# A change to a kernel

A Trainium2 kernel in Tile. Each change is traced through the code before it is run; then its result is given, and at the end why.

## The inputs

From the reference program:

~~~python
D_MODEL = 2048
BATCH = 1
SEQ = 512
DEPTH = 1
CHUNK = 128
GM_WIDTH = D_MODEL // 4
GM_HEAD_DIM = 128
GM_HEADS = GM_WIDTH // GM_HEAD_DIM
ATT_WIDTH = D_MODEL // 4
ATT_HEAD_DIM = 64
ATT_HEADS = ATT_WIDTH // ATT_HEAD_DIM
ATT_KV_HEADS = ATT_HEADS // 4
KV_WIDTH = ATT_KV_HEADS * ATT_HEAD_DIM
WINDOW = 128
SSM_WIDTH = D_MODEL // 2
SSM_HEAD_DIM = 64
SSM_HEADS = SSM_WIDTH // SSM_HEAD_DIM
SSM_GROUPS = 2
SSM_STATE = 128
CONV_WIDTH = 4
BC_WIDTH = SSM_GROUPS * SSM_STATE
CONV_CH = SSM_WIDTH + 2 * BC_WIDTH
MIX_WIDTH = GM_WIDTH + ATT_WIDTH + SSM_WIDTH
IN_SIZES = (GM_WIDTH, GM_WIDTH, ATT_WIDTH, KV_WIDTH, KV_WIDTH, SSM_WIDTH, CONV_CH, SSM_HEADS)
IN_WIDTH = 2 * GM_WIDTH + ATT_WIDTH + 2 * KV_WIDTH + SSM_WIDTH + CONV_CH + SSM_HEADS
D_FF = 4 * D_MODEL
NEG_INF = -1e30
EPS = 1e-6
kernel_name = 'hybrid_gmlp_swa_ssd_parallel_heads'
_drawn_inputs = setup_inputs
def setup_inputs(seed: int = 0) -> dict:
    key = jax.random.key(seed)
    ks = jax.random.split(key, 26)
    L, D = DEPTH, D_MODEL
    def nrm(k, shape, scale):
        return jax.random.normal(k, shape, jnp.float32) * scale
    dt0 = jnp.exp(jax.random.uniform(ks[15], (L, SSM_HEADS), jnp.float32, np.log(1e-3), np.log(1e-1)))
    return {
        'x': nrm(ks[0], (BATCH, SEQ, D), 1.0),
        'c': nrm(ks[1], (BATCH, D), 1.0),
        'ada_w': nrm(ks[2], (L, D, 6 * D), 0.5 * D ** -0.5),
        'ada_b': nrm(ks[3], (L, 6 * D), 0.02),
        'norm1_g': 1.0 + nrm(ks[4], (L, D), 0.05),
        'w_in': nrm(ks[5], (L, D, IN_WIDTH), D ** -0.5),
        'gm_ln_g': 1.0 + nrm(ks[6], (L, GM_HEADS, GM_HEAD_DIM), 0.05),
        'gm_ln_b': nrm(ks[7], (L, GM_HEADS, GM_HEAD_DIM), 0.02),
        'gm_ws': nrm(ks[8], (L, GM_HEADS, CHUNK, CHUNK), CHUNK ** -0.5),
        'gm_bs': 1.0 + nrm(ks[9], (L, GM_HEADS, CHUNK), 0.05),
        'gm_norm_g': 1.0 + nrm(ks[10], (L, GM_WIDTH), 0.05),
        'attn_sinks': nrm(ks[11], (L, ATT_HEADS), 0.5),
        'attn_norm_g': 1.0 + nrm(ks[12], (L, ATT_WIDTH), 0.05),
        'conv_w': nrm(ks[13], (L, CONV_WIDTH, CONV_CH), CONV_WIDTH ** -0.5),
        'conv_b': nrm(ks[14], (L, CONV_CH), 0.02),
        'dt_bias': dt0 + jnp.log(-jnp.expm1(-dt0)),
        'a_log': jnp.log(jax.random.uniform(ks[16], (L, SSM_HEADS), jnp.float32, 1.0, 16.0)),
        'd_skip': 1.0 + nrm(ks[17], (L, SSM_HEADS), 0.1),
        'ssm_norm_g': 1.0 + nrm(ks[18], (L, SSM_WIDTH), 0.05),
        'w_out': nrm(ks[19], (L, MIX_WIDTH, D), MIX_WIDTH ** -0.5),
        'norm2_g': 1.0 + nrm(ks[20], (L, D), 0.05),
        'w_mlp1': nrm(ks[21], (L, D, D_FF), D ** -0.5),
        'w_mlp2': nrm(ks[22], (L, D_FF, D), D_FF ** -0.5),
        'final_norm_g': 1.0 + nrm(ks[23], (D,), 0.05),
    }
def setup_inputs(seed=0):
    import zlib
    import numpy as np
    out = dict(_drawn_inputs(seed))
    spreads = {}
    factors = {'norm1_g': 3.137,
     'gm_ln_g': 104.527,
     'gm_ln_b': 200.0,
     'gm_bs': 74.667,
     'gm_norm_g': 7.046,
     'attn_sinks': 31.707,
     'attn_norm_g': 8.0,
     'conv_b': 8.0,
     'd_skip': 116.938,
     'ssm_norm_g': 5.164,
     'norm2_g': 5.097}
    for name, (base, spread) in spreads.items():
        noise = np.random.default_rng([zlib.crc32(name.encode()), seed]).standard_normal(out[name].shape)
        drawn = base * np.exp(spread * noise) if base else spread * noise
        out[name] = __import__('jax').numpy.asarray(drawn.astype(out[name].dtype))
    for name, factor in factors.items():
        out[name] = (out[name] * factor).astype(out[name].dtype)
    return out
~~~

## The kernel

This version passes the check below. Parts that the changes do not touch are left out, as marked.

~~~python
from contextlib import ExitStack
import numpy as np
import concourse.bass as bass
import concourse.tile as tile
from concourse import mybir
from concourse.masks import make_identity
from concourse._compat import with_exitstack
F32 = mybir.dt.float32
F32R = mybir.dt.float32r
AF = mybir.ActivationFunctionType
ALU = mybir.AluOpType
AX = mybir.AxisListType
P = 128
D = 2048
T = 512
KT = D // P
FF = 4 * D
NFT = FF // P
NCH = T // P
HT = T // 2
KP = 4
NCK = NFT // (2 * KP)
GELU_C = 0.7978845608028654
GELU_A = 0.044715 ** 0.5
MASKED = -(2.0 ** 103)
OFF_U, OFF_VA, OFF_Q, OFF_K, OFF_VB, OFF_Z, OFF_X, OFF_DT = 0, 512, 1024, 1536, 1664, 1792, 2816, 4352
def _cols(start, n=P):
    return list(range(start, start + n))
def _q_cols(i):
    return _cols(OFF_Q + 64 * i, 64) + _cols(OFF_Q + 64 * (i + 4), 64)
FIRST = (4, 3)
SECOND = (_cols(OFF_X + 7 * P, 512), _cols(OFF_X + 11 * P) + _cols(OFF_Z, 384))
def w_in_plan():
    plan = [(_cols(OFF_VA, 256) + _cols(OFF_VB, 128), 1), (_cols(OFF_VA + 256, 256) + _cols(OFF_DT, 16), 1)]
    plan += [(_cols(OFF_Z + 3 * P), 4), (_cols(OFF_K), 4)]
    plan += [(_q_cols(i), 4) for i in range(4)]
    plan += [(_cols(OFF_U + P * i), 4) for i in range(4)]
    plan += [(_cols(OFF_Z + P * i), 4) for i in range(4, 8)]
    return plan
def _slots(sizes):
    at, o = {}, 0
    for k, n in sizes:
        at[k] = (o, n)
        o += n
    return at, o
PAR, PAR_N = _slots([("ada_b", 96), ("norm1_g", 16), ("norm2_g", 16), ("gm_ln_g", 4), ("gm_ln_b", 4),
                     ("gm_norm_g", 4), ("attn_norm_g", 4), ("conv_w", 48), ("conv_b", 12), ("d_skip", 8), ("ssm_norm_g", 8)])
ROW, ROW_N = _slots([("dt_bias", 16), ("a_log", 16), ("attn_sinks", 16), ("gm_bs", 512)])
def add_pieces(stream, sizes):
    offs = [0]
    for n in sizes:
        offs.append(offs[-1] + n * P)
    count = [0, {}]
    def up(n):
        for _ in range(n):
            stream.add(sizes[count[0]], offs[count[0]])
            count[0] += 1
    def up4(c):
        up(4 * len(range(max(7, 4 * c), 4 * c + 4)))
    def down(c):
        for q in range(4):
            for f in range(4 * c, 4 * c + 4):
                count[1][q, f] = offs[count[0]]
                count[0] += 1
    last = NFT // 4 - 1
    up(len(sizes) - 4 * (NFT - 7) - 4 * NFT)
    up4(0)
    up4(1)
    for c in range(last):
        if c + 2 <= last:
            up4(c + 2)
        down(c)
    down(last)
    return count[1]
def mix_rows():
    rows = []
    for i in range(4):
        rows += _cols(512 + 64 * i, 64) + _cols(512 + 64 * (i + 4), 64)
    return rows + _cols(0, 512) + _cols(1024, 1024)
class Stream:
    def __init__(self, tc, pool, dram, ahead, bufs):
        self.tc, self.nc, self.pool, self.dram, self.ahead, self.bufs = tc, tc.nc, pool, dram, ahead, bufs
        self.sizes, self.offs = [], []
        self.done, self.next, self.tiles, self.last = 0, 0, {}, None
    def add(self, n, off):
        self.sizes.append(n)
        self.offs.append(off)
    def load(self, i, pool, tag):
        n, o = self.sizes[i], self.offs[i]
        bufs = self.bufs[0] if tag == "w_raw" else 2
        raw = pool.tile([P, n], F32, tag=tag, bufs=bufs, name=f"{tag}_{i}")
        self.nc.sync.dma_start(raw, self.dram[o:o + P * n].rearrange("(p n) -> p n", p=P))
        return raw
    def emit(self, i):
        nc, n = self.nc, self.sizes[i]
        pool = self.early if i < 2 * KT and i % 2 else self.pool
        raw = self.load(i, pool, "w_raw")
        hi = pool.tile([P, n], F32R, tag="w_hi", bufs=self.bufs[1], name=f"w_hi{i}")
        lo = pool.tile([P, n], F32R, tag="w_lo", bufs=self.bufs[1], name=f"w_lo{i}")
        with self.tc.issue_after(self.split.ins):
            self.split = nc.scalar.copy(hi, raw)
        self.in_order(lambda: nc.vector.tensor_sub(lo, raw, hi.bitcast(F32)))
        self.tiles[i] = (hi, lo, raw)
    def in_order(self, make):
        with self.tc.issue_after(self.last.ins):
            self.last = make()
    def prefetch(self, upto):
        while self.done < min(upto, len(self.sizes)):
            if self.done < 4 * KT:
                self.emit(self.done)
            else:
                with self.tc.high_priority():
                    self.emit(self.done)
            self.done += 1
    def take(self):
        i = self.next
        self.next += 1
        self.prefetch(i + 1 + self.ahead)
        return self.tiles.pop(i)
@with_exitstack
def trunk_kernel(ctx: ExitStack, tc: tile.TileContext, a: dict, out: bass.AP):
    nc = tc.nc
    V, S, G, PE = nc.vector, nc.scalar, nc.gpsimd, nc.tensor
    dram = ctx.enter_context(tc.tile_pool(name="dram", bufs=1, space=bass.MemoryType.DRAM))
    keep = ctx.enter_context(tc.tile_pool(name="keep", bufs=1))
    work_scope = ExitStack()
    groups_scope = ExitStack()
    groups = groups_scope.enter_context(tc.tile_pool(name="groups", bufs=1, side="right"))
    pool = work_scope.enter_context(tc.tile_pool(name="main", bufs=1))
    psum = work_scope.enter_context(tc.tile_pool(name="psum", bufs=4, space=bass.MemoryType.PSUM))
    def mm_bank(name):
        return psum.tile([P, T], F32, tag="mm", bufs=3, name=name)
    def at_bank(name):
        return psum.tile([P, T], F32, tag="at", bufs=3, name=name)
    def aux_bank(name):
        return psum.tile([P, T], F32, tag="aux", bufs=2, name=name)
    def wide_banks(n, name):
        return [(mm_bank if i < 3 else at_bank if i < 6 else aux_bank)(f"{name}{i}") for i in range(n)]
    def tmp(name, n=T):
        return pool.tile([P, n], F32, tag="tmp", bufs=2, name=name)
    def tmp_b(name, n=T):
        return pool.tile([P, n], F32, tag="tmp_b", bufs=2, name=name)
    def group4(name):
        return groups.tile([P, 4, T], F32, tag="p8", bufs=5, name=name)
    def act_pair(name):
        return (pool.tile([P, T], F32R, tag="a_hi", bufs=KT, name=name + "_hi"),
                pool.tile([P, T], F32R, tag="a_lo", bufs=KT, name=name + "_lo"))
    c4 = pool.tile([8, 256], F32, tag="tmp_b", bufs=2, name="c4")
    c4t = pool.tile([8, 256], F32, tag="tmp_b", bufs=2, name="c4t")
    chi, clo = [pool.tile([8, 256], F32R, tag=x, bufs=KT, name="c" + x) for x in ("a_hi", "a_lo")]
    crow = keep.tile([P, D], F32, tag="crow", bufs=1, name="crow")
    identr = keep.tile([P, P], F32R, name="identr")
    ident = identr.bitcast(F32)
    par = keep.tile([P, PAR_N], F32, name="par")
    eye = tmp("eye", P)
    with tc.high_priority():
        nc.sync.dma_start(c4, a["c"].rearrange("(p n) -> p n", p=8))
        make_identity(nc, eye)
        S.activation(c4t, c4, AF.Tanh, scale=0.5)
# ... lines 160 to 174 left out
        ps = mm_bank("ps_warm")
        for _ in range(24):
            PE.matmul(ps[:, :256], lhsT=identr[:8], rhs=chi, start=True, stop=True)
    G.dma_start(par, a["par"])
    par = {k: par[:, o:o + n] for k, (o, n) in PAR.items()}
    adab, n1g = par["ada_b"], par["norm1_g"]
    ones = pool.tile([P, P], F32, name="ones")
    G.memset(ones, 1.0)
    tri = pool.tile([P, P], F32, name="tri")
    G.affine_select(tri, ones, pattern=[[1, P]], compare_op=ALU.is_ge, fill=0.0, base=0, channel_multiplier=-1)
    mod = keep.tile([P, 96], F32, name="mod")
    modh = pool.tile([P, 96], F32, name="modh")
    sec = [slice(KT * i, KT * (i + 1)) for i in range(6)]
    sh1, sc1, g1, sh2, sc2, g2 = [mod[:, x] for x in sec]
    def ada_dot(w, n, acc, i):
        sl = slice(i * 1024, i * 1024 + w.shape[-1])
        return V.scalar_tensor_tensor(w, w, 0.5, crow[:, sl], ALU.mult, ALU.mult, accum_out=acc[:, n:n + 1])
    ada_pool = None
    def ada_piece(n, whole=False):
        if whole or ada_pool:
            both = (ada_pool.tile([P, D], F32, tag="ada", bufs=4, name=f"ada{n}") if ada_pool else
                    groups.tile([P, D], F32, tag="p8", bufs=5, name=f"ada{n}"))
            nc.sync.dma_start(both, a["ada_w"][n])
        for i, acc in ((0, modh), (1, mod)):
            sl = slice(i * 1024, (i + 1) * 1024)
            if whole or ada_pool:
                t = both[:, sl]
            else:
                t = groups.tile([P, 1024], F32, tag="ada", bufs=2, name=f"ada{n}_{i}")
                nc.sync.dma_start(t, a["ada_w"][n][:, sl])
            ada_dot(t, n, acc, i)
    ada_todo = [KT * i + k for i in (2, 4, 3, 5) for k in range(KT)]
    ada_left = KT
    def ada_some(count=1):
        for _ in range(min(count, len(ada_todo) - ada_left)):
            n = ada_todo.pop(0)
            with tc.issue_after(ws.last.ins):
                ada_piece(n)
            x = slice(n, n + 1)
            if n // KT == 3:
                V.scalar_tensor_tensor(mod[:, x], mod[:, x], modh[:, x], adab[:, x], ALU.add, ALU.add)
            elif n % KT == KT - 1:
                x = sec[n // KT]
                V.tensor_add(mod[:, x], mod[:, x], modh[:, x])
                V.tensor_add(mod[:, x], mod[:, x], adab[:, x])
    ws = Stream(tc, pool, a["w"], 2, (3, 3))
    ws.split, ws.last = early_s, early
    early_scope = ExitStack()
    ws.early = early_scope.enter_context(tc.tile_pool(name="early", bufs=1))
    ws.ahead = 2
    w2_offs = add_pieces(ws, [n * kpp for _, n, kpp in a["pieces"]])
    def mms(ps, wh, wl, pair, first, last):
        PE.matmul(ps, lhsT=wh, rhs=pair[0], start=first, stop=False)
        PE.matmul(ps, lhsT=wh, rhs=pair[1], start=False, stop=False)
        PE.matmul(ps, lhsT=wl, rhs=pair[0], start=False, stop=last)
    def full_k(ps, act, nada, each=None):
        for k4 in range(0, KT, 4):
            wh, wl, _ = ws.take()
            for kk in range(4):
                k = k4 + kk
                mms(ps, wh[:, kk * P:(kk + 1) * P], wl[:, kk * P:(kk + 1) * P], act[k], k == 0, k == KT - 1)
            if k4 in nada:
                ada_some()
            if each:
                each()
    def wide_k(banks, widths, k, pair):
        raws, j = [], 0
        for n in widths:
            wh, wl, raw = ws.take()
            raws.append(raw)
            for i in range(n):
                sl = slice(i * P, (i + 1) * P)
                mms(banks[j], wh[:, sl], wl[:, sl], pair, k == 0, k == KT - 1)
                j += 1
        return raws
    def flat(x):
        return x.rearrange("p c t -> p (c t)")
    def chunks(x):
        return x.rearrange("p (c t) -> p c t", c=NCH)
    def sq_sum(src, acc, name, like=lambda x: x):
        if acc is None:
            acc = pool.tile([P, T], F32, tag="acc", bufs=2, name=name + "_a")
            S.activation(like(acc), src, AF.Square)
            return acc
        t = tmp_b(name + "_q")
        S.activation(like(t), src, AF.Square)
        V.tensor_add(acc, acc, t)
        return acc
    def newton(v, sums, r, t, width):
        V.tensor_scalar(v, sums, 1.0 / width, 1e-6, ALU.mult, ALU.add)
        S.activation(r, v, AF.Sqrt)
        V.reciprocal(r, r)
        V.tensor_mul(t, r, r)
        V.tensor_mul(t, t, v)
        V.tensor_scalar(t, t, -0.5, 1.5, ALU.mult, ALU.add)
        V.tensor_mul(r, r, t)
    def row_inv_rms(acc, width, name):
        ps = aux_bank("ps_" + name)
        for c in range(NCH):
            PE.matmul(ps[:, 2 * c:2 * c + 2], lhsT=acc[:, c * P:(c + 1) * P], rhs=ones[:, :2], start=True, stop=True)
        w = pool.tile([P, 3, NCH], F32, tag="st", bufs=2, name=name)
        v, r, t = w[:, 0], w[:, 1], w[:, 2]
        newton(v, ps[:, :2 * NCH].rearrange("p (c i) -> p c i", i=2)[:, :, 0], r, t, width)
        for c in range(NCH):
            PE.matmul(ps[:, c * P:(c + 1) * P], lhsT=r[:, c:c + 1].to_broadcast([P, P]), rhs=ident, start=True, stop=True)
        return ps
    def pair_of(src, scale, name, like=lambda x: x):
        pair = act_pair(name)
        S.activation(like(pair[0]), src, AF.Copy, scale=scale)
        V.scalar_tensor_tensor(like(pair[1]), src, scale, like(pair[0].bitcast(F32)), ALU.mult, ALU.subtract)
        return pair
    def norm_pair(src, r, scale, shift, name):
        pair = act_pair(name)
        t = tmp(name + "_t")
        V.scalar_tensor_tensor(t, src, scale, r, ALU.mult, ALU.mult)
        S.activation(pair[0], t, AF.Identity, bias=shift)
        V.scalar_tensor_tensor(pair[1], t, shift, pair[0].bitcast(F32), ALU.add, ALU.subtract)
        return pair
    def shift_part(acc, raw, col, k):
        if k == 0:
            V.tensor_scalar(acc, raw, col, None, ALU.mult)
        else:
            V.scalar_tensor_tensor(acc, raw, col, acc, ALU.mult, ALU.add)
    def shift_columns(acc, where, name):
        ps = aux_bank("ps_" + name)
        cols = where.tile([P, 7, 2], F32, name=name)
        for j in range(7):
            PE.matmul(ps[:, 2 * j:2 * j + 2], lhsT=acc[j // 4][:, j % 4 * P:(j % 4 + 1) * P], rhs=ones[:, :2],
                      start=True, stop=True)
        V.tensor_copy(cols, ps[:, :14].rearrange("p (j n) -> p j n", n=2))
        return cols
    xT = [group4(f"xT{i}") for i in range(4)]
    def x_tile(k):
        return xT[k // 4][:, k % 4]
    a1 = pool.tile([P, KT], F32, name="a1")
    b1 = pool.tile([P, KT], F32, name="b1")
    with tc.issue_after(early.ins):
        V.tensor_scalar(b1, adab[:, sec[1]], 1.0, None, ALU.add)
    banks = wide_banks(7, "ps_x")
    acc1 = None
    xn = 0
    for k in range(KT):
        while xn < min(KT, 1 + (k * 5 + 3) // 4):
            nc.sync.dma_start(x_tile(xn), a["xT"][xn])
            with tc.issue_after(ws.split.ins):
                sq = tmp_b(f"sq1_{xn}") if xn else pool.tile([P, T], F32, tag="acc", bufs=2, name="acc1")
# ... lines 321 to 325 left out
        w = ws.early.tile([P, D], F32, tag="ada", bufs=3, name=f"ada{KT + k}")
# ... lines 327 to 331 left out
        pair = act_pair(f"y{k}")
# ... lines 333 to 336 left out
        if k == 14:
            r1 = pool.tile([P, T], F32, tag="acc", bufs=2, name="r1")
            S.copy(r1, row_inv_rms(acc1, D, "n1"))
    early_scope.close()
    ws.ahead = 2
    mix_scope = ExitStack()
    mp = mix_scope.enter_context(tc.tile_pool(name="mixers", bufs=1))
    h = []
    def next_h():
        k = len(h)
        ada_piece(k, k % 2 == 0)
        V.scalar_tensor_tensor(sh1[:, k:k + 1], sh1[:, k:k + 1], modh[:, k:k + 1], adab[:, k:k + 1], ALU.add, ALU.add)
        h.append(norm_pair(x_tile(k), r1, a1[:, k:k + 1], sh1[:, k:k + 1], f"h{k}"))
    next_h()
    pre = []
    for j in range(7):
        t = mp.tile([P, T], F32, tag=("pT", "row", "dcy", "sc")[j // 2], bufs=2 if j < 6 else 1, name=f"pre{j}")
        S.copy(t, banks[j])
        pre.append(t)
    banks = wide_banks(8, "ps_y")
# ... lines 357 to 360 left out
    with tc.issue_after(ws.last.ins), tc.issue_after(ws.split.ins):
        convw = mp.tile([P, 12, 4], F32, name="convw")
        convb = mp.tile([P, 12], F32, name="convb")
# ... lines 364 to 366 left out
        brow = mp.tile([P, ROW_N], F32, name="brow")
# ... lines 368 to 377 left out
        G.affine_select(band, band, pattern=[[-1, 2 * P]], compare_op=ALU.is_ge, fill=MASKED, base=P, channel_multiplier=1)
        G.affine_select(band, band, pattern=[[1, 2 * P]], compare_op=ALU.is_ge, fill=MASKED, base=-1, channel_multiplier=-1)
        bandr = mp.tile([P, 4 * P], F32R, name="bandr")
# ... lines 381 to 383 left out
        wT = mp.tile([P, 4, P], F32, name="wT")
        S.dma_start(wT, a["gm_ws"].rearrange("h s t -> s h t"))
        V.tensor_mul(wT, wT, tri.unsqueeze(1).to_broadcast([P, 4, P]))
    def conv_silu(dst, src, i):
        acc = tmp(f"conv{i}")
        S.activation(acc, src, AF.Identity, bias=convb[:, i:i + 1], scale=convw[:, i, 3:4])
        for s in range(1, 4):
            V.scalar_tensor_tensor(acc[:, s:], src[:, :T - s], convw[:, i, 3 - s:4 - s], acc[:, s:], ALU.mult, ALU.add)
        S.activation(dst, acc, AF.Tanh)
        V.scalar_tensor_tensor(dst, dst, 1.0, acc, ALU.add, ALU.mult)
    def gelu2(dst, src, t):
        S.activation(t, src, AF.Square, scale=GELU_A)
        V.scalar_tensor_tensor(t, t, 1.0, src, ALU.add, ALU.mult)
        S.activation(t, t, AF.Tanh, scale=GELU_C)
        V.scalar_tensor_tensor(dst, t, 1.0, src, ALU.add, ALU.mult)
    def silu2(dst, src):
        S.activation(dst, src, AF.Tanh, scale=0.5)
        V.scalar_tensor_tensor(dst, dst, 1.0, src, ALU.add, ALU.mult)
    xs = [group4("xs0"), group4("xs1")]
    sz = group4("sz")
    bcT = [mp.tile([P, T], F32, tag="bc", bufs=4, name=f"bc{j}") for j in range(4)]
# ... lines 405 to 412 left out
    def fm_tile(name, nada=None):
        ps = mm_bank(name)
        full_k(ps, h, (4,) if nada is None else nada)
        return ps
    shw = [mp.tile([P, n * P], F32, tag="xdt", bufs=2, name=f"shw{i}") for i, n in enumerate(FIRST)]
    va = group4("va")
    vb = mp.tile([P, NCH, P], F32, name="vb")
    dt = mp.tile([P, NCH, 16], F32, name="dt")
    for g, n in ((0, 384), (1, 272)):
        banks = [(mm_bank if c < 2 else at_bank)(f"ps_tm{g}_{c}") for c in range(NCH)]
# ... lines 423 to 444 left out
    def first_xs():
        shb = shift_columns(shw, mp, "shb")
        for j in range(7):
            V.tensor_mul(pre[j], pre[j], r1)
            S.activation(pre[j], pre[j], AF.Identity, bias=shb[:, j, 0:1])
            conv_silu(xs[j // 4][:, j % 4], pre[j], j)
    ps = aux_bank("ps_rowsum")
    PE.matmul(ps, lhsT=ones, rhs=flat(wT), start=True, stop=True)
    for i in range(4):
        V.scalar_tensor_tensor(gb[:, i], ps[:, i * P:(i + 1) * P], lnb[:, i:i + 1], gb[:, i], ALU.mult, ALU.add)
    def c_steps():
        n = NCH * 16
        x = dt.rearrange("p c h -> p (c h)")
        e, s, s2, q, acs, etot, dec = [mp.tile([P, n], F32, name=x) for x in ("sp_e", "sp_s", "sp_s2", "sp_q", "acs", "etot", "dec")]
# ... lines 459 to 473 left out
        ps = aux_bank("ps_acs")
# ... lines 475 to 483 left out
        rows = mp.tile([n, P], F32, name="acs_rows")
        V.tensor_copy(rows, pt[:n, :P])
        scratch = dram.tile([n * P], F32, name="acs_dram")
# ... lines 487 to 489 left out
    def a_norm():
        st = mp.tile([P, 16, 6], F32, name="ln_st")
        mv = mp.tile([P, 16, 2], F32, name="ln_mv")
# ... lines 493 to 496 left out
        v, r, t = [mp.tile([P, 16], F32, name=x) for x in ("ln_v", "ln_r", "ln_t")]
# ... lines 498 to 510 left out
    def a_tile(i):
        return va[:, :, i * P:(i + 1) * P]
    def a_gate(i):
        ps = aux_bank(f"ps_gate{i}")
        for c in range(NCH):
            PE.matmul(ps[:, c * P:(c + 1) * P], lhsT=va[:, c, i * P:(i + 1) * P], rhs=wT[:, i], start=True, stop=True)
        V.scalar_tensor_tensor(a_tile(i), chunks(ps), lng[:, i:i + 1], gb[:, i].unsqueeze(1).to_broadcast([P, NCH, P]),
                               ALU.mult, ALU.add)
    state = [mp.tile([P, 8, 64], F32, name=f"state{g}") for g in range(2)]
    def c_unit(g, c):
# ... lines 521 to 525 left out
        xdt = mp.tile([P, 8, 64], F32, tag="xdt", bufs=2, name=f"xdt{g}_{c}")
# ... lines 527 to 529 left out
        cbm = mp.tile([P, P], F32, tag="cbm", bufs=1, name=f"cbm{g}_{c}")
        V.tensor_mul(cbm, pc[:, :P], tri)
        last = c == NCH - 1
        if not last:
            PE.transpose(pc[:, P:2 * P], bT[g][:, cs], ident)
            btok = mp.tile([P, P], F32, tag="btok", bufs=1, name=f"btok{g}_{c}")
            S.copy(btok, pc[:, P:2 * P])
            xdd = mp.tile([P, 8, 64], F32, tag="xdd", bufs=1, name=f"xdd{g}_{c}")
# ... lines 538 to 540 left out
        py = aux_bank(f"ps_y{g}_{c}")
        for q in range(2):
            row = mp.tile([P, 4, P], F32, tag="row", bufs=2, name=f"row{g}_{c}_{q}")
            o = (16 * c + 8 * g + 4 * q) * P
            nc.sync.dma_start(flat(row), acs_rows[o:o + 4 * P].partition_broadcast(P))
            m = mp.tile([P, 4, P], F32, tag="dcy", bufs=2, name=f"dcy{g}_{c}_{q}")
# ... lines 547 to 571 left out
    def b_unit(i, bp, qT, kT, po):
        pss = [at_bank(f"ps_s{i}_{bp}_{g}").rearrange("p (b j q) -> p b j q", b=2, j=2) for g in range(2)]
        sc = mp.tile([P, 2, 2, 2 * P], F32, tag="sc", bufs=1, name=f"sc{i}_{bp}")
        sm = mp.tile([P, 3, 4], F32, tag="sm", bufs=2, name=f"sm{i}_{bp}")
# ... lines 576 to 602 left out
        for bb in range(2):
            b = 2 * bp + bb
            ppt = at_bank(f"ps_pt{i}_{b}").rearrange("p (j g q) -> p j g q", j=2, g=2)
            pT = mp.tile([P, 2, 2, P], F32, tag="pT", bufs=2, name=f"pT{i}_{b}")
# ... lines 607 to 616 left out
    kT = mp.tile([P, T], F32, name="kT")
# ... lines 618 to 624 left out
    for i in range(4):
        qT = mp.tile([P, T], F32, tag="qT", bufs=2, name=f"qT{i}")
# ... lines 627 to 639 left out
        ps = fm_tile(f"ps_u{i}", ((0, 8), (0, 8), (4, 12), (8,))[i])
# ... lines 641 to 667 left out
    ada_pool = late_scope.enter_context(tc.tile_pool(name="late", bufs=1))
    x1 = []
    acc2 = None
    def x1_tile(n, ps):
        nonlocal acc2
        if n % 4 == 0:
            x1.append(group4(f"x1_{n // 4}"))
        dst = x1[n // 4][:, n % 4]
        xin = tmp(f"xin{n}")
        nc.sync.dma_start(xin, a["xT"][n])
        V.scalar_tensor_tensor(dst, ps, g1[:, n:n + 1], xin, ALU.mult, ALU.add)
        acc2 = sq_sum(dst, acc2, f"sq2_{n}")
    banks = [(at_bank if n < 3 else mm_bank)(f"ps_w{n}") for n in range(4)]
# ... lines 681 to 687 left out
    for n in range(4, KT):
        ps = mm_bank(f"ps_w{n}")
        full_k(ps, mix, (0, 8))
        x1_tile(n, ps)
    ada_some(len(ada_todo))
    ada_left = KT
    a2 = pool.tile([P, KT], F32, name="a2")
    V.scalar_tensor_tensor(a2, sc2, 1.0, par["norm2_g"], ALU.add, ALU.mult)
    ada_pool = None
    late_scope.close()
    mlp_scope = ExitStack()
    mlp = mlp_scope.enter_context(tc.tile_pool(name="mlp", bufs=1))
    shw = [mlp.tile([P, n * P], F32, name=f"shw2_{i}") for i, n in enumerate(FIRST)]
    banks = wide_banks(7, "ps_m")
    y2, h2 = [], []
    def next_y2():
        k = len(y2)
        if k < KT:
            y2.append(pair_of(x1[k // 4][:, k % 4], a2[:, k:k + 1], f"y2_{k}"))
    def next_h2():
        k = len(h2)
        if k < KT:
            h2.append(norm_pair(x1[k // 4][:, k % 4], r2, a2[:, k:k + 1], sh2[:, k:k + 1], f"h2_{k}"))
    for _ in range(2):
        next_y2()
    for k in range(KT):
        next_y2()
        if k == 3:
            r2 = pool.tile([P, T], F32, tag="acc", bufs=2, name="r2")
            S.copy(r2, row_inv_rms(acc2, D, "n2"))
        raws = wide_k(banks, FIRST, k, y2[k])
        for acc, raw in zip(shw, raws):
            shift_part(acc, raw, sh2[:, k:k + 1], k)
        ada_some()
        if k >= 3:
            next_h2()
    for _ in range(KT):
        next_h2()
    shb2 = shift_columns(shw, mlp, "shb2")
    ada_left = 0
    x1_dram = dram.tile([T, D], F32, name="x1_dram")
    x1_todo = [(q, t) for q in range(4) for t in range(NCH)]
    def x1_tokens():
        if not x1_todo:
            return
        q, t = x1_todo.pop(0)
        ts = slice(t * P, (t + 1) * P)
        ps = at_bank(f"ps_x1t{q}_{t}")
        for j in range(4):
            PE.transpose(ps[:, j * P:(j + 1) * P], x1[q][:, j, ts], ident)
        o = tmp_b(f"x1t{q}_{t}")
        S.copy(o, ps)
        nc.sync.dma_start(x1_dram[ts, q * T:(q + 1) * T], o)
    hid_dram = [dram.tile([7, P, 2, KP, HT], F32, name=f"hid_dram{c}") for c in range(NCK)]
    def relu2(dst, ps, cols):
        if cols is None:
            S.activation(dst, ps, AF.Relu)
        else:
            V.tensor_mul(dst, ps, r2)
            S.activation(dst, dst, AF.Relu, bias=cols)
        V.tensor_mul(dst, dst, dst)
    def halves(x, i):
        return x[:, i:i + 2].rearrange("p h t -> p (h t)")
    slot = {5: 0, 2: 1, 7: 2, 1: 3, 6: 4, 3: 5, 4: 6}
    bufs = {"raw": 7, "hs": 3, "hi": 4, "lo": 4}
    pools, count = {}, {}
    def w2_tile(tag, shape, dtype, name):
        i = count.get(tag, 0)
        count[tag] = i + 1
        t = f"{tag}{i % bufs[tag]}"
        pools.setdefault(t, pools["now"])
        return pools[t].tile(shape, dtype, tag=t, bufs=1, name=name)
    def raw_tile(name):
        return w2_tile("raw", [P, KP, T], F32, name)
    def raw_block(p, c, key):
        b = raw_tile(f"b{key}_{p}_{c}")
        for half in range(2):
            o = w2_offs[2 * p + int(key[1]) - 1, 8 * c + 4 * half + int(key[0]) - 1]
            w = bass.AP(a["w"].tensor, o, [[T, P], [2 * P * T, 2], [1, T]])
            nc.sync.dma_start(b[:, 2 * half:2 * half + 2], w)
        return b
    def order_of(p, c):
        return (2, 4, 1, 6, 3, 5, 7) if p and c == NCK - 1 else (2, 6, 4, 1, 3, 7, 5)
# ... lines 771 to 802 left out
    def factors():
        for p in range(2):
            for c in range(NCK):
                for m, raw in zip(order_of(p, c), right_factors(p, c)):
                    i = slot[m]
                    hs = w2_tile("hs", [P, 2, KP, HT], F32R, f"hs{p}_{c}_{i}")
                    nc.sync.dma_start(hs.bitcast(F32), hid_dram[c][i])
                    yield p, c, m, hs, raw
    def split(p, c, m, hs, raw):
        hi = w2_tile("hi", [P, KP, T], F32R, f"v_hi{p}_{c}_{m}")
        lo = w2_tile("lo", [P, KP, T], F32R, f"v_lo{p}_{c}_{m}")
        S.copy(hi, raw)
        V.tensor_sub(lo, raw, hi.bitcast(F32))
        return p, c, m, hs, hi, lo
    todo = factors()
    ahead = []
    x = None
    for n in range(NFT):
        if n == NFT - 2:
            groups_scope.close()
            edge = ctx.enter_context(tc.tile_pool(name="edge", bufs=1, side="right", reuse_waits="tile"))
            edge.tile([P, 120], F32, name="edge")
            pools["now"] = ctx.enter_context(tc.tile_pool(name="w2a", bufs=1, side="right", reuse_waits="tile"))
            ahead.append(split(*next(todo)))
            second = next(todo)
        if n < 7:
            ps, cols = banks[n], shb2[:, n, 0:1]
        else:
            ps, cols = mm_bank(f"ps_m{n}"), None
            full_k(ps, h2, (4, 12) if n == 7 else (4,), x1_tokens if n > 7 else None)
        if n % 2 == 0:
            x = mlp.tile([P, 7, HT], F32, tag="hx", bufs=2, name=f"hx{n // 2}")
            relu2(halves(x, 0), ps, cols)
            continue
        relu2(halves(x, 5), ps, cols)
# ... lines 838 to 842 left out
        hi = mlp.tile([P, 7, HT], F32R, tag="hx_hi", bufs=2, name=f"hx_hi{n // 2}")
        lo = mlp.tile([P, 7, HT], F32R, tag="hx_lo", bufs=2, name=f"hx_lo{n // 2}")
        S.copy(hi, x)
        V.tensor_sub(lo, x, hi.bitcast(F32))
        for part, y in enumerate((hi, lo)):
            nc.sync.dma_start(hid_dram[n // (2 * KP)][:, :, part, n // 2 % KP].rearrange("i p t -> p i t"), y.bitcast(F32))
    ada_some(len(ada_todo))
    mlp_scope.close()
    work_scope.close()
    pools["now"] = ctx.enter_context(tc.tile_pool(name="w2b", bufs=1, reuse_waits="tile"))
    psum = ctx.enter_context(tc.tile_pool(name="psum2", bufs=1, space=bass.MemoryType.PSUM, reuse_waits="tile"))
    rot = [psum.tile([P, T], F32, name=f"ps_rot{t}") for t in range(2)]
    kept = {m: [psum.tile([P, T], F32, name=f"ps_d{m}_{t}") for t in range(2)] for m in (1, 6, 7)}
    def product(ps, hs, hi, lo, t, first, last):
        ts = slice(t * P, (t + 1) * P)
        for k in range(KP):
            PE.matmul(ps, lhsT=hs[:, 0, k, ts], rhs=hi[:, k], start=(first and k == 0), stop=False)
            PE.matmul(ps, lhsT=hs[:, 1, k, ts], rhs=hi[:, k], start=False, stop=False)
        for k in range(KP):
            PE.matmul(ps, lhsT=hs[:, 0, k, ts], rhs=lo[:, k], start=False, stop=(last and k == KP - 1))
    ahead.append(split(*second))
    ahead.append(split(*next(todo)))
    late = ctx.enter_context(tc.tile_pool(name="late2", bufs=1, reuse_waits="tile"))
    st = keep.tile([P, NCH, 8], F32, name="fin")
    grow = late.tile([P, 4, T], F32, name="g2row")
    frow = keep.tile([P, 4, T], F32, tag="crow", bufs=1, name="frow")
    def sum_tile(name):
        return late.tile([P, 2, T], F32, tag="sum", bufs=10, name=name)
    def final_rows(h):
        for j in range(8):
            n = 8 * h + j
            PE.matmul(rot[j // 4][:, j % 4 * P:(j % 4 + 1) * P], lhsT=g2[:, n:n + 1].to_broadcast([P, P]), rhs=ident,
                      start=True, stop=True)
            if j % 4 == 3:
                S.copy(grow[:, n // 4], rot[j // 4])
        if h:
            nc.sync.dma_start(flat(frow), a["final_norm_g"].partition_broadcast(P))
    def add(d, s):
        V.tensor_add(d, d, s)
    def sub(d, s):
        V.tensor_sub(d, d, s)
    def add_ps(d, ps):
        for t in range(2):
            add(d[:, t], ps[t])
    def both(x):
        return x.unsqueeze(1).to_broadcast([P, 2, T])
    def x1_part(h, q):
        return x1_dram[2 * h * P:2 * (h + 1) * P, q * T:(q + 1) * T].rearrange("(t p) n -> p t n", p=P)
    x2 = {}
    def times_g2(q, d):
        V.tensor_mul(d, d, both(grow[:, q]))
    def times_norm(q, d):
        V.tensor_mul(d, d, both(frow[:, q]))
    def add_x1(h, q, d):
        G.dma_start(d, x1_part(h, q), accum_op=ALU.add)
    def squares(h, q, d, ts=(0, 1)):
        x2[h, q] = d
        for t in ts:
            y = late.tile([P, T], F32, tag="sq", bufs=2, name=f"fin_q{h}_{q}_{t}")
            S.activation(y, d[:, t], AF.Square, accum_out=st[:, 2 * h + t, q:q + 1])
    def first_half_steps(s):
        blocks = ((1, 0, s[2]), (1, 1, s[0]), (0, 0, s[4]), (0, 1, s[3]))
        for h, q, d in blocks:
            yield times_g2(q, d)
            add_x1(h, q, d)
        for h, q, d in blocks:
            squares(h, q, d)
            yield times_norm(q, d)
    def scales(h, ts):
        s = st[:, 2 * h:2 * h + 2][:, ts]
        v, r, n = s[:, :, 4], s[:, :, 5], s[:, :, 6]
        V.tensor_reduce(v, s[:, :, :4], AX.X, ALU.add)
        newton(v, v, r, n, D)
        return s[:, :, 5:6]
    def write_out(h, r, ts, qs):
        for q, e in qs:
            d = x2[h, q]
# ... lines 920 to 930 left out
    for i in range(2 * NCK * 7):
        p, c, m, hs, hi, lo = ahead.pop(0)
# ... lines 933 to 935 left out
        last, end = c == NCK - 1, p and c == NCK - 1
# ... lines 937 to 940 left out
        ps = kept.get(m, rot)
# ... lines 942 to 1013 left out
        elif m == 5:
# ... lines 1015 to 1020 left out
            for t in range(2):
                sub(sums[4][:, t], ps[t])
def _pieces(w, cols, kpp):
    k = w.shape[0] // P
    g = w[:, cols].reshape(k // kpp, kpp, P, len(cols)).transpose(0, 2, 1, 3)
    return [np.ascontiguousarray(p).reshape(-1) for p in g]
def _weights(w_in, w_out, w1, w2):
    parts, meta = [], []
    def add(w, cols, kpp):
        got = _pieces(w, cols, kpp)
        parts.extend(got)
        meta.extend(("w", len(cols), kpp) for _ in got)
    def add_wide(w, groups):
        for k in range(KT):
            for cols in groups:
                add(w[k * P:(k + 1) * P], cols, 1)
    add_wide(w_in, (_cols(OFF_X, 512), _cols(OFF_X + 512, 384)))
    add_wide(w_in, SECOND)
    for cols, kpp in w_in_plan():
# ... lines 1040 to 1042 left out
    for n in range(4, KT):
        add(w_out, _cols(n * P), 4)
    def up(c):
        for n in range(max(7, 4 * c), 4 * c + 4):
            add(w1, _cols(n * P), 4)
    def down(c):
        for q in range(4):
            for f in range(4 * c, 4 * c + 4):
                add(w2[f * P:(f + 1) * P], _cols(q * 512, 512), 1)
    add_wide(w1, (_cols(0, 512), _cols(512, 384)))
    last = NFT // 4 - 1
# ... lines 1054 to 1062 left out
def _column(v):
    return v.reshape(-1, P).T
# ... lines 1065 to 1085 left out
def build(arrays, meta):
    import concourse.bacc as bacc
    nc = bacc.Bacc("TRN2", target_bir_lowering=False, num_devices=1)
    aps = {k: nc.dram_tensor("in_" + k, v.shape, mybir.dt.from_np(v.dtype), kind="ExternalInput").ap()
           for k, v in arrays.items()}
    aps["pieces"] = meta
    out = nc.dram_tensor("out", (T, D), F32, kind="ExternalOutput").ap()
    with tile.TileContext(nc) as tc:
        trunk_kernel(tc, aps, out)
    return nc
def kernel(**inputs):
    from concourse.bass_utils import run_bass_kernel_spmd
    arrays, meta = layout(inputs)
    nc = build(arrays, meta)
    r = run_bass_kernel_spmd(nc, [{"in_" + k: v for k, v in arrays.items()}], core_ids=[0])
    return r.results[0]["out"].reshape(1, T, D)
~~~

## The check

Each version is built for the chip and then run in the instruction-level simulator with its race detector on. The run must end, and the outputs must be finite and agree with the reference within bounds. A version can fail by a data race, a semaphore race, a deadlock, NaN or inf, wrong values, a read of memory that it has not written, or a refusal by the build. The simulator fills memory that was never written with NaN and refuses most reads of bytes that still belong to an earlier tile. Tile gives a tile its slot at its first write; tiles of one tag take their slots in the order in which the code first writes them, while other ready work may be reordered; a deadlock over slots is found when the kernel is built.

## Change 1, to the kernel above

~~~diff
--- before.py
+++ after.py
@@ -20,6 +20,8 @@
 HT = T // 2
 KP = 4
 NCK = NFT // (2 * KP)
+KH = KT // 2
+N0 = 12
 GELU_C = 0.7978845608028654
 GELU_A = 0.044715 ** 0.5
 MASKED = -(2.0 ** 103)
@@ -50,13 +52,19 @@
     offs = [0]
     for n in sizes:
         offs.append(offs[-1] + n * P)
-    count = [0, {}]
+    count = [0, {}, {}]
     def up(n):
         for _ in range(n):
             stream.add(sizes[count[0]], offs[count[0]])
             count[0] += 1
     def up4(c):
-        up(4 * len(range(max(7, 4 * c), 4 * c + 4)))
+        for n in range(max(7, 4 * c), 4 * c + 4):
+            if n < N0:
+                up(4)
+            else:
+                for i in range(4):
+                    count[2][n, i] = offs[count[0]]
+                    count[0] += 1
     def down(c):
         for q in range(4):
             for f in range(4 * c, 4 * c + 4):
@@ -71,7 +79,7 @@
             up4(c + 2)
         down(c)
     down(last)
-    return count[1]
+    return count[2], count[1]
 def mix_rows():
     rows = []
     for i in range(4):
@@ -125,8 +133,13 @@
     keep = ctx.enter_context(tc.tile_pool(name="keep", bufs=1))
     work_scope = ExitStack()
     groups_scope = ExitStack()
+    edge = ctx.enter_context(tc.tile_pool(name="edge", bufs=1, side="right"))
+    edge.tile([P, 120], F32, name="edge")
     groups = groups_scope.enter_context(tc.tile_pool(name="groups", bufs=1, side="right"))
-    pool = work_scope.enter_context(tc.tile_pool(name="main", bufs=1))
+    acts_scope = ExitStack()
+    acts = acts_scope.enter_context(tc.tile_pool(name="acts", bufs=1, side="right"))
+    main_scope = ExitStack()
+    pool = main_scope.enter_context(tc.tile_pool(name="main", bufs=1))
     psum = work_scope.enter_context(tc.tile_pool(name="psum", bufs=4, space=bass.MemoryType.PSUM))
     def mm_bank(name):
         return psum.tile([P, T], F32, tag="mm", bufs=3, name=name)
@@ -143,11 +156,11 @@
     def group4(name):
         return groups.tile([P, 4, T], F32, tag="p8", bufs=5, name=name)
     def act_pair(name):
-        return (pool.tile([P, T], F32R, tag="a_hi", bufs=KT, name=name + "_hi"),
-                pool.tile([P, T], F32R, tag="a_lo", bufs=KT, name=name + "_lo"))
+        return (acts.tile([P, T], F32R, tag="a_hi", bufs=KT, name=name + "_hi"),
+                acts.tile([P, T], F32R, tag="a_lo", bufs=KT, name=name + "_lo"))
     c4 = pool.tile([8, 256], F32, tag="tmp_b", bufs=2, name="c4")
     c4t = pool.tile([8, 256], F32, tag="tmp_b", bufs=2, name="c4t")
-    chi, clo = [pool.tile([8, 256], F32R, tag=x, bufs=KT, name="c" + x) for x in ("a_hi", "a_lo")]
+    chi, clo = [acts.tile([8, 256], F32R, tag=x, bufs=KT, name="c" + x) for x in ("a_hi", "a_lo")]
     crow = keep.tile([P, D], F32, tag="crow", bufs=1, name="crow")
     identr = keep.tile([P, P], F32R, name="identr")
     ident = identr.bitcast(F32)
@@ -183,7 +196,7 @@
     tri = pool.tile([P, P], F32, name="tri")
     G.affine_select(tri, ones, pattern=[[1, P]], compare_op=ALU.is_ge, fill=0.0, base=0, channel_multiplier=-1)
     mod = keep.tile([P, 96], F32, name="mod")
-    modh = pool.tile([P, 96], F32, name="modh")
+    modh = keep.tile([P, 96], F32, name="modh")
     sec = [slice(KT * i, KT * (i + 1)) for i in range(6)]
     sh1, sc1, g1, sh2, sc2, g2 = [mod[:, x] for x in sec]
     def ada_dot(w, n, acc, i):
@@ -222,7 +235,7 @@
     early_scope = ExitStack()
     ws.early = early_scope.enter_context(tc.tile_pool(name="early", bufs=1))
     ws.ahead = 2
-    w2_offs = add_pieces(ws, [n * kpp for _, n, kpp in a["pieces"]])
+    w1_offs, w2_offs = add_pieces(ws, [n * kpp for _, n, kpp in a["pieces"]])
     def mms(ps, wh, wl, pair, first, last):
         PE.matmul(ps, lhsT=wh, rhs=pair[0], start=first, stop=False)
         PE.matmul(ps, lhsT=wh, rhs=pair[1], start=False, stop=False)
@@ -695,23 +708,50 @@
     V.scalar_tensor_tensor(a2, sc2, 1.0, par["norm2_g"], ALU.add, ALU.mult)
     ada_pool = None
     late_scope.close()
+    acts_scope.close()
     mlp_scope = ExitStack()
-    mlp = mlp_scope.enter_context(tc.tile_pool(name="mlp", bufs=1))
-    shw = [mlp.tile([P, n * P], F32, name=f"shw2_{i}") for i, n in enumerate(FIRST)]
+    h2_pool = mlp_scope.enter_context(tc.tile_pool(name="h2", bufs=1, side="right", reuse_waits="tile"))
+    h2_tiles = [[h2_pool.tile([P, T], F32R, name=f"h2_{k}_{x}") for k in range(KT)] for x in ("hi", "lo")]
+    y2_scope = ExitStack()
+    acts = y2_scope.enter_context(tc.tile_pool(name="y2", bufs=1, reuse_waits="tile"))
+    last4 = group4("last4")
+    shw = [last4[:, 0], last4[:, 1, :FIRST[1] * P]]
     banks = wide_banks(7, "ps_m")
     y2, h2 = [], []
     def next_y2():
         k = len(y2)
         if k < KT:
-            y2.append(pair_of(x1[k // 4][:, k % 4], a2[:, k:k + 1], f"y2_{k}"))
+            src, scale = x1[k // 4][:, k % 4], a2[:, k:k + 1]
+            pair = [acts.tile([P, T], F32R, tag=f"y2_{x}", bufs=5, name=f"y2_{k}_{x}") for x in ("hi", "lo")]
+            S.activation(pair[0], src, AF.Copy, scale=scale)
+            V.scalar_tensor_tensor(pair[1], src, scale, pair[0].bitcast(F32), ALU.mult, ALU.subtract)
+            y2.append(pair)
     def next_h2():
         k = len(h2)
         if k < KT:
-            h2.append(norm_pair(x1[k // 4][:, k % 4], r2, a2[:, k:k + 1], sh2[:, k:k + 1], f"h2_{k}"))
+            x = x1[k // 4][:, k % 4]
+            V.scalar_tensor_tensor(x, x, a2[:, k:k + 1], r2, ALU.mult, ALU.mult)
+            S.activation(x, x, AF.Identity, bias=sh2[:, k:k + 1])
+            hi, lo = h2_tiles[0][k], h2_tiles[1][k]
+            S.copy(hi, x)
+            V.tensor_sub(lo, x, hi.bitcast(F32))
+            h2.append((hi, lo))
+    x1_dram = dram.tile([T, D], F32, name="x1_dram")
+    x1_todo = [(q, t) for q in range(4) for t in range(NCH)]
+    def x1_tokens():
+        q, t = x1_todo.pop(0)
+        ts = slice(t * P, (t + 1) * P)
+        ps = aux_bank(f"ps_x1t{q}_{t}")
+        for j in range(4):
+            PE.transpose(ps[:, j * P:(j + 1) * P], x1[q][:, j, ts], ident)
+        o = tmp_b(f"x1t{q}_{t}")
+        S.copy(o, ps)
+        nc.sync.dma_start(x1_dram[ts, q * T:(q + 1) * T], o)
     for _ in range(2):
         next_y2()
     for k in range(KT):
         next_y2()
+        x1_tokens()
         if k == 3:
             r2 = pool.tile([P, T], F32, tag="acc", bufs=2, name="r2")
             S.copy(r2, row_inv_rms(acc2, D, "n2"))
@@ -723,21 +763,11 @@
             next_h2()
     for _ in range(KT):
         next_h2()
-    shb2 = shift_columns(shw, mlp, "shb2")
-    ada_left = 0
-    x1_dram = dram.tile([T, D], F32, name="x1_dram")
-    x1_todo = [(q, t) for q in range(4) for t in range(NCH)]
-    def x1_tokens():
-        if not x1_todo:
-            return
-        q, t = x1_todo.pop(0)
-        ts = slice(t * P, (t + 1) * P)
-        ps = at_bank(f"ps_x1t{q}_{t}")
-        for j in range(4):
-            PE.transpose(ps[:, j * P:(j + 1) * P], x1[q][:, j, ts], ident)
-        o = tmp_b(f"x1t{q}_{t}")
-        S.copy(o, ps)
-        nc.sync.dma_start(x1_dram[ts, q * T:(q + 1) * T], o)
+    shb2 = shift_columns(shw, pool, "shb2")
+    y2_scope.close()
+    x_pool = mlp_scope.enter_context(tc.tile_pool(name="hx", bufs=1, side="right", reuse_waits="tile"))
+    burst_scope = ExitStack()
+    burst = burst_scope.enter_context(tc.tile_pool(name="burst", bufs=1, side="right", reuse_waits="tile"))
     hid_dram = [dram.tile([7, P, 2, KP, HT], F32, name=f"hid_dram{c}") for c in range(NCK)]
     def relu2(dst, ps, cols):
         if cols is None:
@@ -816,39 +846,157 @@
         return p, c, m, hs, hi, lo
     todo = factors()
     ahead = []
-    x = None
-    for n in range(NFT):
-        if n == NFT - 2:
-            groups_scope.close()
-            edge = ctx.enter_context(tc.tile_pool(name="edge", bufs=1, side="right", reuse_waits="tile"))
-            edge.tile([P, 120], F32, name="edge")
-            pools["now"] = ctx.enter_context(tc.tile_pool(name="w2a", bufs=1, side="right", reuse_waits="tile"))
-            ahead.append(split(*next(todo)))
-            second = next(todo)
-        if n < 7:
-            ps, cols = banks[n], shb2[:, n, 0:1]
-        else:
-            ps, cols = mm_bank(f"ps_m{n}"), None
-            full_k(ps, h2, (4, 12) if n == 7 else (4,), x1_tokens if n > 7 else None)
-        if n % 2 == 0:
-            x = mlp.tile([P, 7, HT], F32, tag="hx", bufs=2, name=f"hx{n // 2}")
-            relu2(halves(x, 0), ps, cols)
-            continue
-        relu2(halves(x, 5), ps, cols)
+    def hidden(i):
+        where = burst if i in (1, 3) else x_pool
+        return where.tile([P, 7, HT], F32, tag="hx", bufs=1, name=f"hx{i}")
+    def left_factors(i, x):
         a11, a21, a12, a22 = x[:, 0], x[:, 1], x[:, 5], x[:, 6]
         V.tensor_sub(x[:, 2], a12, a22)
         V.tensor_sub(a12, a12, a11)
         V.tensor_sub(x[:, 3], a22, a12)
         V.tensor_sub(x[:, 4], a21, x[:, 3])
-        hi = mlp.tile([P, 7, HT], F32R, tag="hx_hi", bufs=2, name=f"hx_hi{n // 2}")
-        lo = mlp.tile([P, 7, HT], F32R, tag="hx_lo", bufs=2, name=f"hx_lo{n // 2}")
+        where = burst if i in (1, 3) else x_pool
+        hi = where.tile([P, 7, HT], F32R, tag="hx_hi", bufs=1, name=f"hx_hi{i}")
+        lo = x.bitcast(F32R)
         S.copy(hi, x)
         V.tensor_sub(lo, x, hi.bitcast(F32))
-        for part, y in enumerate((hi, lo)):
-            nc.sync.dma_start(hid_dram[n // (2 * KP)][:, :, part, n // 2 % KP].rearrange("i p t -> p i t"), y.bitcast(F32))
-    ada_some(len(ada_todo))
+        for part, y in enumerate((hi.bitcast(F32), x)):
+            nc.sync.dma_start(hid_dram[i // KP][:, :, part, i % KP].rearrange("i p t -> p i t"), y)
+    h2_sums = {}
+    def next_sums():
+        if len(h2_sums) == KH:
+            return
+        k = KH - 1 - len(h2_sums)
+        a, b = [x1[i // 4][:, i % 4] for i in (k, k + KH)]
+        h11, h21, h12, h22 = a[:, :HT], a[:, HT:], b[:, :HT], b[:, HT:]
+        t = tmp(f"h2s{k}", HT)
+        hi = sum_pool.tile([P, 2, T], F32R, name=f"h2s_hi{k}")
+        V.tensor_sub(t, h12, h22)
+        V.tensor_sub(h12, h12, h11)
+        V.tensor_sub(h22, h22, h12)
+        V.tensor_sub(h21, h21, h22)
+        S.copy(hi[:, 0, :HT], t)
+        S.copy(hi[:, 1], b)
+        S.copy(hi[:, 0, HT:], h21)
+        V.tensor_sub(h11.bitcast(F32R), t, hi[:, 0, :HT].bitcast(F32))
+        V.tensor_sub(b.bitcast(F32R), b, hi[:, 1].bitcast(F32))
+        V.tensor_sub(h21.bitcast(F32R), h21, hi[:, 0, HT:].bitcast(F32))
+        h2_sums[k] = [(hi[:, 0, :HT], h11), (hi[:, 1, :HT], h12), (hi[:, 1, HT:], h22), (hi[:, 0, HT:], h21)]
+    sum_pool = None
+    x = None
+    for n in range(N0):
+        if n == 8:
+            burst_scope.close()
+            sum_pool = mlp_scope.enter_context(tc.tile_pool(name="h2s", bufs=1, side="right", reuse_waits="tile"))
+        if n < 7:
+            ps, cols = banks[n], shb2[:, n, 0:1]
+        else:
+            ps, cols = mm_bank(f"ps_m{n}"), None
+            full_k(ps, h2, (), next_sums if n > 7 else None)
+        if n % 2 == 0:
+            x = hidden(n // 2)
+            relu2(halves(x, 0), ps, cols)
+            continue
+        relu2(halves(x, 5), ps, cols)
+        left_factors(n // 2, x)
+    main_scope.close()
+    pairs_scope = ExitStack()
+    pairs = pairs_scope.enter_context(tc.tile_pool(name="pairs", bufs=1, reuse_waits="tile"))
+    work_scope.close()
+    psum = pairs_scope.enter_context(tc.tile_pool(name="psum1", bufs=1, space=bass.MemoryType.PSUM, reuse_waits="tile"))
+    pair_raw = {m: last4[:, 2 * i:2 * i + 2].rearrange("p c t -> p (c t)") for i, m in enumerate((3, 2))}
+    def w1_block(i, key):
+        o = w1_offs[2 * i + int(key[1]) - 1, 2 * int(key[0]) - 2]
+        return bass.AP(a["w"].tensor, o, [[T, P], [P * T, 2], [1, T]])
+    def pair_tile(i, m):
+        if m in pair_raw:
+            return pair_raw[m]
+        return pairs.tile([P, 2 * T], F32, tag=f"w1_{m}", bufs=1, name=f"w1_{i}_{m}")
+    def w1_load(t, i, key, more=None):
+        t2 = t.rearrange("p (c t) -> p c t", c=2)
+        nc.sync.dma_start(t2, w1_block(i, key))
+        if more:
+            G.dma_start(t2, w1_block(i, more), accum_op=ALU.add)
+    def w1_factors():
+        for i in range(N0 // 2, NFT // 2):
+            q4 = pair_tile(i, 5)
+            w1_load(q4, i, "12", "22")
+            t = pair_tile(i, 3)
+            w1_load(t, i, "22")
+            yield i, 3, t
+            w11 = pair_tile(i, 2)
+            w1_load(w11, i, "11")
+            yield i, 2, w11
+            yield i, 5, q4
+            V.tensor_add(w11, w11, q4)
+            yield i, 1, w11
+            w21 = pair_tile(i, 4)
+            w1_load(w21, i, "21")
+            yield i, 4, w21
+            q5 = pair_tile(i, 6)
+            w1_load(q5, i, "12", "11")
+            V.tensor_add(w21, w21, w11)
+            yield i, 7, w21
+            yield i, 6, q5
+    def w1_split(i, m, raw):
+        hi = pairs.tile([P, 2 * T], F32R, tag="w1_hi", bufs=3, name=f"w1_hi{i}_{m}")
+        lo = pairs.tile([P, 2 * T], F32R, tag="w1_lo", bufs=3, name=f"w1_lo{i}_{m}")
+        S.copy(hi, raw)
+        ws.last = V.tensor_sub(lo, raw, hi.bitcast(F32))
+        return i, m, hi, lo
+    def left(m, k):
+        if m in (5, 2):
+            return [h2[k][j][:, (0 if m == 5 else HT):][:, :HT] for j in range(2)]
+        if m == 4:
+            return [h2[k + KH][j][:, HT:] for j in range(2)]
+        hi, lo = h2_sums[k][{7: 0, 3: 1, 1: 2, 6: 3}[m]]
+        return hi, lo.bitcast(F32R)
+    def up_product(ps, m, hi, lo):
+        for k in range(KH):
+            ks = slice(k * P, (k + 1) * P)
+            xh, xl = left(m, k)
+            PE.matmul(ps, lhsT=hi[:, ks], rhs=xh, start=(k == 0), stop=False)
+            PE.matmul(ps, lhsT=hi[:, ks], rhs=xl, start=False, stop=False)
+        for k in range(KH):
+            PE.matmul(ps, lhsT=lo[:, k * P:(k + 1) * P], rhs=left(m, k)[0], start=False, stop=(k == KH - 1))
+    def square(dst, src):
+        S.activation(dst, src, AF.Relu)
+        S.activation(dst, dst, AF.Square)
+    todo1 = w1_factors()
+    ahead1 = [w1_split(*next(todo1)) for _ in range(2)]
+    ada_left = 0
+    for i in range(N0 // 2, NFT // 2):
+        four = psum.tile([P, 4, HT], F32, tag="four", bufs=2, name=f"ps_z{i}_4")
+        two = psum.tile([P, 2, HT], F32, tag="two", bufs=2, name=f"ps_z{i}_2")
+        one = psum.tile([P, 1, HT], F32, tag="one", bufs=2, name=f"ps_z{i}_1")
+        bank = {4: four[:, 0], 5: four[:, 1], 2: four[:, 2], 3: four[:, 3], 7: two[:, 0], 6: two[:, 1], 1: one[:, 0]}
+        for m in (3, 2, 5, 1, 4, 7, 6):
+            _, _, hi, lo = ahead1.pop(0)
+            up_product(bank[m], m, hi, lo)
+            if m == 4:
+                x = hidden(i)
+                z = pairs.tile([P, 2, HT], F32, tag="z", bufs=1, name=f"z{i}")
+                V.tensor_sub(z, four[:, 0:4:3], four[:, 1:3])
+                V.tensor_add(x[:, 1:6:4], four[:, 2:4], four[:, 0:2])
+                V.tensor_add(z, z, one.to_broadcast([P, 2, HT]))
+                square(x[:, 1:6:4], x[:, 1:6:4])
+            elif m == 6:
+                V.tensor_add(x[:, 0:7:6], z, two)
+                square(x[:, 0:7:6], x[:, 0:7:6])
+            for y in (next(todo1, None),):
+                if y:
+                    ahead1.append(w1_split(*y))
+            if m == 1 and i % 5 != 4 and ada_todo:
+                ada_piece(ada_todo.pop(0))
+        left_factors(i, x)
+    V.tensor_add(g2, g2, modh[:, sec[5]])
+    V.tensor_add(g2, g2, adab[:, sec[5]])
+    pairs_scope.close()
     mlp_scope.close()
-    work_scope.close()
+    groups_scope.close()
+    pools["now"] = ctx.enter_context(tc.tile_pool(name="w2a", bufs=1, side="right", reuse_waits="tile"))
+    ahead.append(split(*next(todo)))
+    second = next(todo)
     pools["now"] = ctx.enter_context(tc.tile_pool(name="w2b", bufs=1, reuse_waits="tile"))
     psum = ctx.enter_context(tc.tile_pool(name="psum2", bufs=1, space=bass.MemoryType.PSUM, reuse_waits="tile"))
     rot = [psum.tile([P, T], F32, name=f"ps_rot{t}") for t in range(2)]
~~~

### Trace

1. The diff, hunk by hunk.
 - Constants `KH`=8 and `N0`=12. `add_pieces` records offsets for n≥12 in `count[2]` instead of streaming them.
 - `edge` moves to the bottom of the right stack. `acts` (a_hi, a_lo) becomes a right pool. `main` gets its own scope, and `modh` moves to `keep`.
 - h2 gets a dedicated right pool, y2 a 5-buffer left pool, and `last4` takes a p8 slot and hosts `shw`.
 - `x1_tokens` moves into the k loop and uses aux banks. `next_h2` normalizes x1 in place.
 - `burst`, `hx` and `h2s` pools are added. Rows n<12 are computed plainly, and `next_sums` builds Winograd left factors.
 - For pairs 6 to 31 there is a seven-product loop with `pairs` in SBUF and `four`, `two`, `one` in PSUM. Then come the g2 finish, the scope closes and w2a.

2. Offsets. Each n≥7 has four pieces of 4·128=512 columns per partition. `w1_block(i, key)` takes n=2i+c-1 and piece 2r-2, with AP `[[T, P], [P * T, 2], [1, T]]`. For i=6, key "21", this is n=12, pieces 2 and 3, contiguous, covering k tiles 8 to 15. For i=31, key "12", it is n=63. Both are in `w1_offs`, and every n≥12 is recorded because `up4` covers c=3 to 15.

3. Is x1 overwritten before its tokens are stored? `x1_tokens` at trip k handles (k//4, k%4), and `next_h2` starts at k=3 with index k-3. At k=3, token (0,3) is issued before x1[0] column 0 is rewritten. At k=7, (1,3) precedes index 4. At k=15, (3,3) precedes index 12. y2 runs at least two indices ahead. Program order is right, and Tile tracks the WAR.

4. p8 slots: x1 holds four and `last4` the fifth. `shw` needs 512 and 384 columns, which are `last4[:, 0]` and `last4[:, 1, :384]`. `shift_part` at k=0 writes them before reading. Later `pair_raw` reuses the tile after `shift_columns` has read it, and the dependency is on the same tile.

5. `next_sums` is called 16 times over n=8 to 11, and 8 calls build k=7 to 0. Each reads x1 tiles k and k+8, which hold h2 values since all `next_h2` are done. `full_k` reads `h2_tiles`, not x1, so the in-place rewriting does no harm. `h2s` opens at n==8 after `burst` (pairs 1 and 3) closes, and `burst` is the top of the right stack.

6. Algebra, with h11 and h21 the token halves of tile k, and h12 and h22 those of tile k+8.
 - P2=h21·w11 and P4=h22·w21, whose sum is C21, placed at x[1].
 - P5=h11(w12+w22) and P3=(h12-h11)w22, whose sum is C12, placed at x[5].
 - C11=P4-P5+P1+P7 and C22=P3-P2+P1+P6 both expand correctly with W=w11+w12+w22.
 - `four[:, 0:4:3]` is (P4,P3) and `four[:, 1:3]` is (P5,P2), so the signs agree. The formula as written is sound.

7. PSUM space and flags. `four` is 4096 bytes, two banks, ×2; `two` is one bank ×2; `one` is padded to a bank ×2. That is 8 banks. Products 4/5, 2/3 and 7/6 share banks. Each opens with `start=(k == 0)`, but the order 3,2,5,1,4,7,6 closes one group before its bank neighbour starts. The Trainium skill's PSUM page says the clear affects bits, not data, so the finished half survives.

8. SBUF in the pair loop, bytes per partition.
 - Right: 480 + groups (40960+8192) + h2 65536 + hx 14336 + h2s 32768 = 162272.
 - Left: keep about 8192+512+896+384+384+128=10496; pairs 3·4096+6·4096+2048=38912.
 - The sum is 211680 against about 208 KiB. It fits by about 1,200, apart from any `keep` tile in left-out lines.

9. Splits. `w1_hi` and `w1_lo` have 3 slots, with two ahead and one in use, so the next split waits only for past products. `yield i, 2, w11` is split before `V.tensor_add(w11, w11, q4)` rewrites it. The `G.dma_start(..., accum_op=ALU.add)` follows the sync load of the same tile, and accumulate on GpSimd is the legal queue.

10. Ada: section 5 has 16 pieces left. The loop has 26 trips less i=9,14,19,24,29, which is 21, enough for all. g2 is finished before `final_rows`, and `modh` now lives in `keep`.

11. Operand legality of the new evacuations. At m==4: `V.tensor_sub(z, four[:, 0:4:3], four[:, 1:3])`. Both tensor inputs are slices of `four`, allocated from `psum1` with `space=bass.MemoryType.PSUM`. The next line, `V.tensor_add(x[:, 1:6:4], four[:, 2:4], four[:, 0:2])`, also has two PSUM tensor inputs. Is that allowed? The Trainium skill's PSUM page says a VectorE instruction may take at most one tensor input from PSUM; with two, the second reads as zeros without an error. Neither input is a pointer scalar, and the instruction is not a match pair, so the stated exceptions do not apply.

12. Consequence if it were executed as the chip does: z=(P4,P3) and x[1]=P2, x[5]=P3, losing P5, P2 and P4. All 26 pairs would be wrong and finite. The other PSUM uses, `z, z, one...` and `x[:, 0:7:6], z, two`, have one PSUM input each and are legal.

13. Remaining: `lo = x.bitcast(F32R)` in `left_factors` is written in place elementwise and then stored by DMA. Scope closes run in stack order on each side: pairs on the left; h2s, hx, h2, groups on the right. Nothing fails there.

14. Weighing. Slots, offsets, algebra and space close. The two-PSUM-input VectorE instructions break a hardware rule on every schedule. The printed lines do not show whether the builder checks it. A refused operand comes before any run; without a check, the outcome is wrong values, or a pass if the simulator does not model the rule. The forecast is a refusal at build, with wrong values second.

Verdict before the run: the build refuses it (chance of passing: 27 in 100).

### Result

The version was refused by the build.

~~~text
AssertionError: tensor_tensor: in0 and in1 cannot both be in PSUM; an instruction reads at most one non-scalar input from PSUM (copy one to SBUF first)
  line 1247, in kernel: nc = build(arrays, meta)
  line 1242, in build: trunk_kernel(tc, aps, out)
  line 979, in trunk_kernel: V.tensor_sub(z, four[:, 0:4:3], four[:, 1:3])
~~~

## Why change 1 failed

Another version passed the same check. Against the failing version (the hunks that bear on the fault; 4 others are left out):

~~~diff
--- before.py
+++ after.py
@@ -973,11 +976,16 @@
         for m in (3, 2, 5, 1, 4, 7, 6):
             _, _, hi, lo = ahead1.pop(0)
             up_product(bank[m], m, hi, lo)
-            if m == 4:
+            if m == 2:
+                z = pairs.tile([P, 3, HT], F32, tag="z", bufs=1, name=f"z{i}")
+                S.copy(z[:, 1], bank[2])
+            elif m == 5:
+                S.copy(z[:, 0:3:2], four[:, 1:2].to_broadcast([P, 2, HT]))
+            elif m == 4:
                 x = hidden(i)
-                z = pairs.tile([P, 2, HT], F32, tag="z", bufs=1, name=f"z{i}")
-                V.tensor_sub(z, four[:, 0:4:3], four[:, 1:3])
-                V.tensor_add(x[:, 1:6:4], four[:, 2:4], four[:, 0:2])
+                V.tensor_add(x[:, 1:6:4], z[:, 1:3], four[:, 0:4:3])
+                z = z[:, 0:2]
+                V.tensor_sub(z, four[:, 0:4:3], z)
                 V.tensor_add(z, z, one.to_broadcast([P, 2, HT]))
                 square(x[:, 1:6:4], x[:, 1:6:4])
             elif m == 6:
~~~

The message names `V.tensor_sub(z, four[:, 0:4:3], four[:, 1:3])`. The tile `four` comes from `psum1`, opened with `space=bass.MemoryType.PSUM`, and both inputs are non-scalar slices of it: products 4 and 3 minus products 5 and 2. The builder asserts that a `tensor_tensor` has at most one non-scalar input from PSUM, so tracing stops at the first trip, i=6, when m is 4. The rule stands in the message, and the Trainium skill's PSUM page states the same limit for VectorE.

The next line, `V.tensor_add(x[:, 1:6:4], four[:, 2:4], four[:, 0:2])`, breaks the rule too, but tracing never reached it.

The repair makes `z` three rows wide. `S.copy(z[:, 1], bank[2])` stores product 2, and `S.copy(z[:, 0:3:2], four[:, 1:2].to_broadcast([P, 2, HT]))` stores product 5 in rows 0 and 2. The add then reads `z[:, 1:3]` (2, 5) with `four[:, 0:4:3]` (4, 3), and the subtraction reads `four[:, 0:4:3]` with `z[:, 0:2]` (5, 2). Each has one PSUM input and gives the same sums: 2+4, 5+3, 4-5, 3-2. That cures the fault and does not merely quiet the assertion.

On a chip. The build refuses this version, so no program exists and nothing reaches a chip.

The trace in hindsight. The forecast was right. Step 11 decided it: it followed both operands to `psum1` and matched them to the one-input rule; the message settles step 14's doubt about a builder check.

Step 12's values are right, and its "losing P5, P2 and P4" lists the zeroed inputs without saying where each is lost: the second inputs are `four[:, 1:3]` and `four[:, 0:2]`, products 5 and 2, then 4 and 5. Reading those as zeros gives z=(P4,P3), x[1]=P2, x[5]=P3; P5 is lost altogether, P2 and P4 each only from one of their two results.

Step 8's keep sum and its total rest partly on left-out lines, as it says; its printed terms recount to 10496, 38912 and 211680. The SBUF fit and step 6's algebra for this version are not run.

To carry over. When a change combines several matmul results straight from PSUM, trace both tensor inputs of each `tensor_add` or `tensor_sub` to their pools: at most one non-scalar input may lie in PSUM.
